# A change to a kernel

A Trainium2 kernel in raw Bass. Each change is traced through the code before it is run; then its result is given, and at the end why.

## The inputs

From the reference program:

~~~python
D_MODEL = 1024
BATCH = 1
SEQ = 512
DEPTH = 1
DEC_BATCH = 8
DEC_SEQ = 1
PAST_LEN = 4096
PAGE_SIZE = 128
HEAD_DIM = 64
NSA_HEADS = 8
NSA_KV_HEADS = 2
NSA_GROUP = NSA_HEADS // NSA_KV_HEADS
NSA_WIDTH = NSA_HEADS * HEAD_DIM
CMP_BLOCK = 32
CMP_STRIDE = 16
CMP_UNITS = CMP_BLOCK // CMP_STRIDE
SEL_BLOCK = 64
N_SELECT = 16
WINDOW = 512
DIFF_HEADS = 8
DIFF_QK_DIM = 32
DIFF_V_DIM = 2 * DIFF_QK_DIM
DIFF_WIDTH = DIFF_HEADS * DIFF_V_DIM
MIX_WIDTH = NSA_WIDTH + DIFF_WIDTH
KV_COLS = 2 * NSA_KV_HEADS * HEAD_DIM
DIFF_QK_COLS = DIFF_HEADS * 2 * DIFF_QK_DIM
PROJ_COLS = NSA_WIDTH + 3 * KV_COLS + 3 * NSA_HEADS + NSA_WIDTH + 2 * DIFF_QK_COLS + 2 * DIFF_WIDTH
ROPE_THETA = 500000.0
ROT_FRACTION = 4
Q_BLOCK = 128
NSA_Q_BLOCK = 64
NORM_EPS = 1e-6
NEG_INF = -1e30
FORCE_SCORE = 1e9
kernel_name = 'hymba_nsa_diffattn_decode_step'
~~~

The reference program's inputs, by name, type and shape:

~~~text
x_prompt: float32 [1, 512, 1024]
x_sample: float32 [8, 1, 1024]
cache_nsa_cmp_kv: float32 [1, 320, 128, 2, 2, 64]
cache_nsa_sel_kv: float32 [1, 320, 128, 2, 2, 64]
cache_diff_k: float32 [1, 320, 128, 8, 2, 32]
cache_diff_v: float32 [1, 320, 128, 8, 64]
state_nsa_win_kv: float32 [1, 8, 512, 2, 2, 64]
page_table: int32 [8, 32]
norm_w: float32 [1, 1024]
w_in: float32 [1, 1024, 3864]
nsa_q_norm: float32 [1, 64]
nsa_kc_norm: float32 [1, 64]
nsa_ks_norm: float32 [1, 64]
nsa_kw_norm: float32 [1, 64]
cmp_pos_k: float32 [1, 32, 64]
cmp_w1_k: float32 [1, 32, 64, 64]
cmp_w2_k: float32 [1, 64, 64]
cmp_pos_v: float32 [1, 32, 64]
cmp_w1_v: float32 [1, 32, 64, 64]
cmp_w2_v: float32 [1, 64, 64]
diff_q_norm: float32 [1, 32]
diff_k_norm: float32 [1, 32]
lambda_q1: float32 [1, 32]
lambda_k1: float32 [1, 32]
lambda_q2: float32 [1, 32]
lambda_k2: float32 [1, 32]
diff_out_norm: float32 [1, 64]
w_out: float32 [1, 1024, 1024]
~~~

## The kernel

This version passes the check below. Parts that the changes do not touch are left out, as marked.

~~~python
import numpy as np
import concourse.bass as bass
from concourse import mybir
from contextlib import ExitStack
F32 = mybir.dt.float32
I32 = mybir.dt.int32
ALU = mybir.AluOpType
ACT = mybir.ActivationFunctionType
AX = mybir.AxisListType
P = 128
D_MODEL, SEQ, DEC = 1024, 512, 8
PAST, PAGE, N_POOL = 4096, 128, 320
PAGES = PAST // PAGE
HD, NH, NKV, GRP = 64, 8, 2, 4
DH, DQ, DV = 8, 32, 64
KC = D_MODEL // P
TILES = SEQ // P
CHUNK, NCHUNK = 512, 8
COLS = CHUNK * NCHUNK
LP = 8
UNITS = PAST // 16
NCMP = UNITS - 1
P_UNITS = SEQ // 16
P_NCMP = P_UNITS - 1
N_CAND = 62
N_TOP = 13
SP_SLOTS = 8
# ... lines 28 to 31 left out
C_QD, C_KD, C_QN = 0, 512, 1024
C_KS, C_KW, C_VS, C_VW = 1536, 1664, 1792, 1920
C_KVC, C_G, C_PAD, C_ZN, C_ZD, C_VD = 2048, 2304, 2328, 2560, 3072, 3584
# ... lines 35 to 37 left out
def const_table():
# ... lines 39 to 62 left out
    par = (row // 4) % 2
# ... lines 64 to 75 left out
    of, bg = row // 16, row % 16
# ... lines 77 to 79 left out
    add = np.where(cand < N_CAND, 2 * ((cand + 1) % 2) + (bg % 2)[:, None], 0)
# ... lines 81 to 85 left out
    at, cols = 0, []
# ... lines 87 to 92 left out
def laid_out(x):
    f = np.ascontiguousarray
    z = np.zeros
    n_pool = x["cache_nsa_cmp_kv"].shape[1]
# ... lines 97 to 103 left out
    w = np.concatenate([q_d, k_d, by_rgd(q_n), kv_s[:, :P], kv_w[:, :P], kv_s[:, P:], kv_w[:, P:],
                        kv_c, g_n, z((D_MODEL, 232), w.dtype), by_rgd(z_n), z_d, v_d], axis=1)
    w_out = x["w_out"][0]
    w_out = np.concatenate([by_rgd(w_out[:512].T).T, w_out[512:]], axis=0)
# ... lines 108 to 116 stand in the diff
    cand = np.arange(64).reshape(8, 8)
    by_block = np.where(cand < N_CAND, table[:, np.minimum((cand + 1) // 2, PAGES - 1)], 0).transpose(1, 0, 2)
    fixed = np.where(np.arange(8)[:, None, None] == 0, table[:, [0, PAGES - 1, 0]][None], 0)
    pages_bg = np.repeat(np.concatenate([by_block, fixed], axis=2), NKV, axis=1).reshape(P, 11)
# ... lines 121 to 127 left out
    return {
# ... lines 129 to 131 left out
        "norm_w": f(np.concatenate([x["norm_w"][0].reshape(KC, P).T, np.tile(x["diff_out_norm"][0], 2)[:, None]], axis=1)),
        "x_nat": f(xs),
        "x_t": f(xs.T.reshape(KC, P, SEQ + DEC).transpose(1, 0, 2)),
        "w_in": f(w.reshape(KC, P, NCHUNK, CHUNK).transpose(2, 1, 0, 3).reshape(NCHUNK, P, KC * CHUNK)),
# ... lines 136 to 143 stand in the diff
        "win_kt": f(win[:, :, 0].reshape(DEC, SEQ, P).transpose(2, 0, 1)),
        "win_v": f(win[:, :, 1].reshape(DEC, 4, P, P).transpose(2, 0, 1, 3)),
        "win_nat": f(win.reshape(DEC, SEQ, 256)),
        "pages": f(x["page_table"].astype(np.int32).reshape(1, DEC * PAGES)),
        "pages_bg": f(pages_bg.astype(np.int32)),
    }
def program(nc, src, dst):
    ctx = ExitStack()
    with ctx:
        def sb(name, shape, dt=F32):
            return ctx.enter_context(nc.sbuf_tensor(name, shape, dt))
        def sem(name):
            return ctx.enter_context(nc.semaphore(name))
        consts = sb("consts", [P, src["consts"].shape[1]])
# ... lines 158 to 172 stand in the diff
        o_parts = sb("o_parts", [P, 3, DEC, GRP])
        o_diff = sb("o_diff", [P, 4, DEC])
        spread = sb("spread", [P, 256])
        pages_bg = sb("pages_bg", [P, 11], I32)
        ones = sb("ones", [P, 1])
        work = sb("work", [P, 160])
        picked = sb("picked", [P, 96])
# ... lines 180 to 184 left out
        small8 = sb("small8", [P, 2048])
        banks = ctx.enter_context(nc.psum_tensor("banks", [P, 8, 512], F32))
        xt_flat = xt[:, :, :].rearrange("p k n -> p (k n)")
        def const(name):
            at, n = CONST_COLS[name]
# ... lines 190 to 195 stand in the diff
        k_ring = ring[:, 0:8192].rearrange("p (s g n) -> p s g n", s=4, g=4)
        w_ring = ring[:, 8192:16384].rearrange("p (s k n) -> p s k n", s=2, k=KC)
        sel_kv = ring[:, 8192:16384].rearrange("p (q s n) -> p q s n", q=8, s=SP_SLOTS)
        x_tok = ring[:, 0:4096].rearrange("p (t n) -> p t n", t=TILES)
# ... lines 200 to 207 stand in the diff
        probs_t = small8[:, :].rearrange("p (g n) -> p g n", g=PAGES)
        kc_n = xn[:, 0:2048].rearrange("p (b n) -> p b n", b=DEC)
# ... lines 210 to 215 stand in the diff
        p_cmp = xn[0:64, 0:256]
# ... lines 217 to 224 left out
        cmp_rows, win_rows = xn[:, 1720:1976], xn[:, 0:256]
# ... lines 226 to 234 stand in the diff
        own_a = small[0:DEC, 40:48]
        gates, new_gates = proj[:, :, C_G:C_G + 24], sample[:, C_G:C_G + 24]
        out_stats = stats[0:DEC, TILES, 0:DH]
        p_rows = proj[:, :, C_KVC:C_G].rearrange("p t (u n) -> p t u n", u=8)
        w1_again = proj[:, :, C_VD:COLS]
# ... lines 240 to 257 left out
        def v_own(half):
# ... lines 259 to 265 stand in the diff
        w_out = ring[:, 8192:16384].rearrange("p (k n) -> p k n", k=KC)
# ... lines 267 to 269 left out
        S = {}
        def s(name):
            if name not in S:
                S[name] = sem(name)
            return S[name]
# ... lines 275 to 281 left out
        def bc(ap, n, at):
# ... lines 283 to 290 stand in the diff
        PICK_AT, NORM_AT, Y_AT = 65, 45, (53, 56, 61, 64)
# ... lines 292 to 338 left out
        def page_dmas(eng, kind, cache, at, to, done):
# ... lines 340 to 342 left out
            for g, pg in enumerate(numbers):
                rows = cache[bass.ds(pg, 1), :, :].rearrange("o p n -> (o p) n")
# ... lines 345 to 352 left out
        def sel_ranked(eng, kind, q, first, last, done="sel_in"):
# ... lines 354 to 359 left out
        def sel_fixed(eng, kind, b, done="sel_in"):
            halves = src["sel_cache"][:, :, :].rearrange("(a h g) k n -> a h k g n", h=2, g=2)
            for t in range(2):
# ... lines 363 to 365 left out
                eng.dma_start(sel_kv[64 * t:64 * t + 64, 2 * (b % 4):2 * (b % 4) + 2, 0, :],
                              halves[bass.ds(at, 1), t, :, :, :].rearrange("o k g n -> (o k) g n")).then_inc(s(done), 16)
# ... lines 368 to 372 left out
        def _(sp):
# ... lines 374 to 380 left out
            def load_v(v):
                if v < 4:
                    sp.wait_ge(s("k_used"), K_STEPS - 3 + v)
# ... lines 384 to 386 left out
            sp.dma_start(norm_w[:, :], src["norm_w"][:, :]).then_inc(s("norm_w_in"), 16)
            for k in range(KC):
                sp.dma_start(xt[:, k, :], src["x_t"][:, k, :]).then_inc(s(f"first_in{k}"), 16)
                sp.dma_start(w_ring[:, 0, k, :], src["w_in"][0, :, CHUNK * k:CHUNK * k + CHUNK]).then_inc(s(f"first_in{k}"), 16)
            sp.dma_start(pages[:, :], src["pages"][:, :]).then_inc(s("pages_in"), 16)
            sp.dma_start(x_tok, src["x_nat"][0:SEQ, :].rearrange("(t p) n -> p t n", p=P)).then_inc(s("x_tok_in"), 16)
# ... lines 393 to 399 stand in the diff
            sp.dma_start(params[:, :], src["params"][:, :].partition_broadcast(P).rearrange("p o n -> p (o n)")).then_inc(s("consts_in"), 16)
# ... lines 401 to 403 left out
            sp.wait_ge(s("pre_ready"), 1)
            load_cmp(sp, mybir.EngineType.SP, 2)
            sp.wait_ge(s("pre_ready"), 2)
# ... lines 407 to 411 left out
            for b in range(2, DEC):
                if b < DEC - 1:
                    sp.wait_ge(s("pre_ready"), b + 1)
# ... lines 415 to 420 left out
                if b in (3, 5, 6):
                    c = {3: 3, 5: 4, 6: 5}[b]
                    sp.wait_ge(s("proj_ready"), 4 * (c - 1))
# ... lines 424 to 434 stand in the diff
                load_k(n)
# ... lines 436 to 440 left out
            for v in range(64):
# ... lines 442 to 456 left out
                if v in (W_OUT_AT, W_OUT_AT + 2):
# ... lines 458 to 460 left out
                    sp.dma_start(w_out[:, :, 512 * c:512 * c + 512], src["w_out"][:, :, 512 * c:512 * c + 512]).then_inc(s(f"w_out_in{c}"), 16)
# ... lines 462 to 481 left out
        def _(pe):
            mm, tr = nc.tensor.matmul, nc.tensor.transpose
# ... lines 484 to 491 left out
            def new_projection(c):
# ... lines 493 to 496 left out
                for m in range(2):
                    for j in range(4):
# ... lines 499 to 528 stand in the diff
                if t == 0:
# ... lines 530 to 535 left out
            def k_step(n):
# ... lines 537 to 543 left out
                for j in range(4):
                    last = mm(banks[32 * j:32 * j + 32, 6 + i % 2, :], q_blk[:, j, b, :],
                              k_ring[:, n % 4, :, P * j:P * j + P], start=b == 0, stop=b == DEC - 1,
                              tile_position=(0, 32 * j))
# ... lines 548 to 568 left out
            pe.wait_ge(s("w1_in"), 48)
# ... lines 570 to 579 stand in the diff
# ... lines 580 to 582 left out
# ... lines 583 to 588 stand in the diff
            second_layer(1)
            for b in range(2, DEC):
                at = K_TURN * (b - 2)
# ... lines 592 to 597 stand in the diff
# ... lines 598 to 613 left out
            for i in range(16):
# ... lines 615 to 621 left out
                if i == 0:
                    pe.wait_ge(s("pre_ready"), DEC)
# ... lines 624 to 679 left out
                if i == 7:
# ... lines 681 to 684 left out
                    mm(banks[0:1, 2, 0:2 * P], ones[:, 0:1], spread[:, :], start=True, stop=True).then_inc(s("index_spread"), 1)
                    turn_blocks("kd2")
                    turn_blocks("kd3")
                if i == 8:
# ... lines 689 to 713 stand in the diff
# ... lines 714 to 788 left out
            def scores_of(j):
# ... lines 790 to 795 left out
                for c in range(2):
                    if kind < 2:
                        at, q, k, rows = 64 * kind + 32 * c, C_QD + P * r, C_KD + P * r, 32
                    else:
                        at, q, k, rows = 64 * c, C_QN + P * r, (C_KS, C_KW)[kind - 2], 64
# ... lines 801 to 818 left out
            def values(m):
# ... lines 820 to 828 left out
                for k in range(keys):
                    c0 = P if k == keys - 1 else 0
                    for h in range(2):
                        mm(banks[64 * h:64 * h + 64, 6, c0:256], proj[:, k, C_VD + P * r + 64 * h:C_VD + P * r + 64 * h + 64],
                                  p_turned_d(h)[:, k, c0:256], start=k == 0, stop=k == keys - 1, tile_position=(0, 64 * h),
                           skip_group_check=True)
                for br, at in ((0, C_VS), (1, C_VW)):
                    for k in range(keys):
                        c0 = P if k == keys - 1 else 0
                        for g in range(2):
                            mm(banks[64 * g:64 * g + 64, 6, 256 + c0:512], proj[:, k, at + 64 * g:at + 64 * g + 64],
                               p_turned_n[:, 2 * br + g, k, c0:256], start=br + k == 0, stop=False, tile_position=(0, 64 * g),
                               skip_group_check=True)
                for g in range(2):
                    last = mm(banks[64 * g:64 * g + 64, 6, 256:512].rearrange("p (t n) -> p t n", t=2), p_vc_block(r)[:, 64 * g:64 * g + 64],
                              proj[:, 2 * tp:2 * tp + 2, C_KVC + P * g:C_KVC + P * g + P], start=False, stop=True,
                              tile_position=(0, 64 * g), skip_group_check=True)
# ... lines 846 to 907 left out
            def sel_turn_max(n):
                pe.wait_ge(s("sel_vector"), sel_step(n, "sel_row_max"))
                mm(banks[64:65, 6, 0:64], small[0:64, 0:1], ident[0:64, 0:64], start=True, stop=True,
                   tile_position=(0, 64)).then_inc(s("sel_tensor"), 1)
            def sel_turn_back(n):
                pe.wait_ge(s("sel_vector"), sel_step(n, "sel_max_paired"))
                mm(banks[64:128, 6, 64:65], sel_line[0:1, 0:64], ones[0:1, 0:1], start=True, stop=True,
                   tile_position=(0, 64)).then_inc(s("sel_tensor"), 1)
            def sel_sums(n):
                pe.wait_ge(s("sel_exps"), n + 1)
                mm(banks[64:128, 6, 72:73], const("pair")[0:64, 0:64], small[0:64, 2:3], start=True, stop=True,
                   tile_position=(0, 64)).then_inc(s("sel_tensor"), 1)
# ... lines 920 to 1029 left out
        def _(act):
            A = nc.scalar.activation
# ... lines 1032 to 1035 left out
            A(x_new, x_new, ACT.Square, accum_out=x_rs[0:DEC, TILES:TILES + 1]).then_inc(s("x_squared"), 1)
            act.wait_ge(s("x_means"), 1)
            A(x_rs[:, :], x_rs[:, :], ACT.Sqrt).then_inc(s("x_roots"), 1)
            def keep_tile(n):
# ... lines 1040 to 1043 left out
                of = banks[:, FIRST_BANKS[t] if c == 0 else 3 + n % 2, 0:width(c)]
                last = A(proj[:, t, c * CHUNK:c * CHUNK + width(c)], of, ACT.Copy, scale=x_rs[:, t:t + 1])
                if 20 <= n < 28:
# ... lines 1047 to 1049 left out
                        act.wait_ge(s("z_done"), n - 21)
# ... lines 1051 to 1066 stand in the diff
                act.wait_ge(s("turned"), n + 1)
                if name[:2] == "kc":
                    h = int(name[2:])
                    A(proj[:, h, C_ZD:C_ZD + 512], of, ACT.Copy).then_inc(s("turned_kept"), 1)
                elif name[:2] == "kv":
                    act.wait_ge(s("turned"), turn_number("kv1") + 1)
                    act.wait_ge(s("p_cmp_stored"), 16)
                    kv = int(name[2:])
# ... lines 1075 to 1079 left out
                else:
# ... lines 1081 to 1084 left out
                    A(turn_home(name), of.rearrange("p (t n) -> p t n", t=TILES), ACT.Copy).then_inc(s("turned_kept"), 1)
            def roots(c):
                at, n = ((0, 16), (16, 16), (32, 8), (40, 4))[c]
                act.wait_ge(s("head_means"), c + 1)
                A(stats[:, 0:TILES, at:at + n], stats[:, 0:TILES, at:at + n], ACT.Sqrt).then_inc(s("head_roots"), 1)
# ... lines 1090 to 1093 left out
            A(stats[0:DEC, TILES, 0:16], stats[0:DEC, TILES, 0:16], ACT.Sqrt).then_inc(s("new_roots"), 1)
# ... lines 1095 to 1118 left out
            for i in range(16):
# ... lines 1120 to 1122 left out
                if i == 1:
# ... lines 1124 to 1126 left out
                    A(kc_stats[:, 0:32], kc_stats[:, 0:32], ACT.Sqrt).then_inc(s("kc_roots"), 1)
# ... lines 1128 to 1147 left out
                    keep_turn("kd3")
# ... lines 1149 to 1158 stand in the diff
                    keep_turn("qn2")
                    keep_turn("qn3")
                    act.wait_ge(s("p_kc_means"), 1)
                    A(kc_stats[0:32, 32:34], kc_stats[0:32, 32:34], ACT.Sqrt).then_inc(s("p_kc_roots"), 1)
                if i == 11:
                    keep_turn("ks")
                    keep_turn("kw")
                    A(gates, gates, ACT.Exp, scale=-1.0).then_inc(s("gate_exps"), 1)
                if i == 12:
                    act.wait_ge(s("win_vector"), step("win_max"))
                    act.wait_ge(s("k_used"), K_STEPS)
                    A(p_win, banks[0:64, 2, :], ACT.Exp, bias=work[0:64, 146:147], accum_out=work[0:64, 147:148]).then_inc(s("win_exps"), 1)
                    act.wait_ge(s("diff_max"), 1)
                    A(scores, scores, ACT.Exp, bias=work[:, 144:145], accum_out=work[:, 145:146]).then_inc(s("diff_exps"), 1)
                    act.wait_ge(s("c_centred"), 1)
                    A(c_exp, banks[:, 6:8, :].rearrange("p g (t n) -> p g t n", t=TILES), ACT.Exp).then_inc(s("c_exps"), 1)
# ... lines 1175 to 1177 left out
                if i == 14:
                    act.wait_ge(s("c_turned"), 1)
                    for g in range(2):
                        A(proj[:, :, C_KVC + P * g:C_KVC + P * g + P], banks[:, 6 + g, :].rearrange("p (t n) -> p t n", t=TILES),
                          ACT.Copy).then_inc(s("c_turned_kept"), 1)
                    keep_turn("z4")
                    keep_turn("z5")
                    for h in range(4):
                        act.wait_ge(s("probs_turned"), h + 1)
                        A(probs_t[:, 8 * h:8 * h + 8, :].rearrange("p g n -> p (g n)"), banks[:, 6 + h % 2, :], ACT.Copy).then_inc(s("probs_kept"), 1)
# ... lines 1188 to 1209 left out
            def keep_b0(j):
                r, tp, t, kind, n = duo(j)
                act.wait_ge(s("turned_p"), j + 1)
                to = p_turned_d(0) if kind == 0 else p_turned_n[:, 2 * (kind - 2), :, :]
# ... lines 1214 to 1267 left out
        def _(dve):
# ... lines 1269 to 1279 left out
            HEADS = ((0, 16, DQ, Q_SCALE_D, ((0, 16, 0),)), (16, 16, DQ, None, ((0, 16, 32),)),
# ... lines 1281 to 1291 left out
            def norm_heads(of, st, c, tmp, rows, table):
                at, n, d, _, weights = HEADS[c]
# ... lines 1294 to 1302 left out
            def invert(st, c):
                at, n, _, scale, _ = HEADS[c]
# ... lines 1305 to 1321 left out
            V.memset(stats[:, :, :], 1.0)
# ... lines 1323 to 1330 stand in the diff
                dve.wait_ge(s(f"first_in{k}"), 32)
# ... lines 1332 to 1335 left out
            dve.wait_ge(s("x_roots"), 1)
# ... lines 1337 to 1342 stand in the diff
            def sum_new(c):
                to, rs = sample[:, c * CHUNK:c * CHUNK + width(c)], x_rs[0:DEC, TILES:TILES + 1]
                dve.wait_ge(s("new_proj_ready"), c + 1)
                L(V.tensor_scalar(to, banks[0:DEC, 5, 0:width(c)], rs, None, ALU.mult))
                for i in range(1, 4):
                    last = V.scalar_tensor_tensor(to, banks[32 * i:32 * i + DEC, 5, 0:width(c)], rs, to, ALU.mult, ALU.add)
                    if i < 3:
                        L(last)
                last.then_inc(s("new_proj_used"), 1)
# ... lines 1352 to 1359 left out
            dve.wait_ge(s("new_roots"), 1)
# ... lines 1361 to 1382 stand in the diff
                    dve.wait_ge(s("pre_ready"), DEC)
# ... lines 1384 to 1411 stand in the diff
                last = mean_squares(sample[:, :], new_st, c, new_tmp)
# ... lines 1413 to 1416 left out
            for c in (1, 2, 3):
                invert(new_st, c)
                last = norm_heads(sample[:, :], new_st, c, new_tmp, DEC, rope[:, TILES, :])
# ... lines 1420 to 1435 stand in the diff
            kc_v = kc_n.rearrange("p (t b) (h d) -> p t (b h) d", t=TILES, d=HD)
            kc_sq = kc_tmp.rearrange("p t (h d) -> p t h d", d=HD)
            kc_st = kc_stats[:, 0:32].rearrange("p (t h) -> p t h", t=TILES)
            dve.wait_ge(s("rows_kept"), DEC)
            L(V.tensor_tensor(kc_sq, kc_v, kc_v, ALU.mult))
            L(V.tensor_reduce(kc_st, kc_sq, AX.X, ALU.add))
            V.tensor_scalar(kc_stats[:, 0:32], kc_stats[:, 0:32], 1.0 / HD, EPS, ALU.mult, ALU.add).then_inc(s("kc_means"), 1)
# ... lines 1443 to 1450 left out
            for nt in range(2):
                for g in range(2):
                    x = kc_tiles[:, nt, :, g, :]
                    last = rotate(x, ropec[:, nt, :], 8, DEC, P, t1, t2)
# ... lines 1455 to 1460 stand in the diff
            sum_new(5)
            dve.wait_ge(s("turned"), turn_number("kc3") + 1)
            norm_of(2, norm_tmp)
            def silu_z(n):
                c, t = n // TILES, n % TILES
                e, z = z_tmp[:, n % 2, :], proj[:, t, c * CHUNK:(c + 1) * CHUNK]
                dve.wait_ge(s("proj_kept"), n + 1)
                L(V.tensor_scalar(e, e, 1.0, None, ALU.add))
                L(V.reciprocal(e, e))
                V.tensor_tensor(z, z, e, ALU.mult).then_inc(s("z_done"), 1)
            dve.wait_ge(s("cmp_tensor"), step("cmp_scored"))
            V.tensor_reduce(small[0:64, 62:63], banks[0:64, 2, 0:NCMP], AX.X, ALU.max, negate=True).then_inc(s("cmp_vector"), 1)
            dve.wait_ge(s("own_scored"), 1)
            V.tensor_copy(scores[:, PAST:PAST + 1], banks[:, 5, 0:1]).then_inc(s("own_read"), 1)
            L(V.memset(p_cmp[:, NCMP:256], 0.0))
            dve.wait_ge(s("cmp_exps"), 1)
# ... lines 1477 to 1483 stand in the diff
            dve.wait_ge(s("cmp_tensor"), step("cmp_probs_turned"))
            L(V.tensor_copy(p_cmp_t, banks[:, 2, 256:384].rearrange("p (n m) -> p n m", n=2)))
            L(V.tensor_reduce(group_one.rearrange("p n m -> p (n m)"), p_cmp_t.rearrange("p n (m r) -> p (n m) r", r=GRP),
# ... lines 1487 to 1511 left out
            for par in range(2):
                one = slot_row.rearrange("p (m t) -> p t m", t=2)[:, par, :]
                last = V.tensor_tensor(spread[:, P * par:P * par + P].rearrange("p (q m) -> p q m", m=SP_SLOTS),
                                       bc(one, 16, 1), const("eye16").unsqueeze(2).broadcast_to([P, 16, SP_SLOTS]), ALU.mult)
            last.then_inc(s("rows_spread"), 1)
# ... lines 1517 to 1522 stand in the diff
            V.tensor_copy(to[:, :, 0:N_TOP:2], turned_ids[:, 0, :, 1:SP_SLOTS])
            V.tensor_copy(to[:, :, 1:N_TOP:2], turned_ids[:, 1, :, 1:SP_SLOTS - 1]).then_inc(s("index_ready"), 1)
            dve.wait_ge(s("cmp_tensor"), step("cmp_out"))
# ... lines 1526 to 1538 stand in the diff
            dve.wait_ge(s("p_rows_ready"), 1)
            L(V.tensor_copy(p_kc, banks[0:32, 5, 0:P]))
            for r in range(GRP):
# ... lines 1542 to 1545 left out
            V.tensor_scalar(kc_stats[0:32, 32:34], kc_stats[0:32, 32:34], 1.0 / HD, EPS, ALU.mult, ALU.add).then_inc(s("p_kc_means"), 1)
# ... lines 1547 to 1549 left out
            L(V.tensor_tensor(kc2, kc2, kc_stats[0:32, 32:34].unsqueeze(2).broadcast_to([32, 2, HD]), ALU.mult))
            L(V.tensor_tensor(kc2, kc2, bc(params[0:32, 256:320], 2, 1), ALU.mult))
# ... lines 1552 to 1560 stand in the diff
            dve.wait_ge(s("c_scored"), 1)
            by_tile = banks[:, 6:8, :].rearrange("p g (t r n) -> p g t r n", t=TILES, r=GRP)
            for g in range(2):
                last = V.tensor_tensor(by_tile[:, g, :, :, :], by_tile[:, g, :, :, :],
                                       bc(const("cmpneg").rearrange("p (t n) -> p t n", t=TILES), GRP, 2), ALU.add)
            L(last)
            heads = banks[:, 6:8, :].rearrange("p g (m n) -> p g m n", n=32)
# ... lines 1568 to 1575 stand in the diff
            dve.wait_ge(s("gate_exps"), 1)
# ... lines 1577 to 1623 left out
            def mask_max(j):
                r, tp, t, kind, n = duo(j)
                dve.wait_ge(s("scored"), j + 1)
                both = banks[:, 2 * (j % 2):2 * (j % 2) + 2, :]
# ... lines 1628 to 1630 left out
            def scale(j):
# ... lines 1632 to 1645 left out
            def keep_b1(j):
                r, tp, t, kind, n = duo(j)
                dve.wait_ge(s("turned_p"), j + 1)
                to = p_turned_d(1) if kind == 1 else p_turned_n[:, 2 * (kind - 2) + 1, :, :]
# ... lines 1650 to 1657 left out
            def add_v(b):
                dve.wait_ge(s("v_used"), 8 * b + 8)
                own, to = own_b[:, b % 4:b % 4 + 1], v_own(b // 4)
# ... lines 1661 to 1665 left out
            def keep_v():
                dve.wait_ge(s("v_picked"), 1)
                for half in range(2):
                    for h in range(2):
                        of = banks[64 * h:64 * h + 64, 7, 32 * half:32 * half + 32].rearrange("p (m b h) -> p h m b", m=4, b=4)
# ... lines 1671 to 1675 left out
            def gate(half, r):
# ... lines 1677 to 1679 left out
                of = spread_at(half, r).rearrange("p (t n) -> p t n", t=2)
# ... lines 1681 to 1684 left out
            def sel_place(n):
# ... lines 1686 to 1688 left out
                for g in range(2):
                    to = sel_kv[64:128, :, SP_SLOTS - 1, 0].rearrange("p (b h) -> p h b", h=2)[:, g, :]
# ... lines 1691 to 1877 left out
    src = {k: nc.dram_tensor(f"in_{k}", a.shape, mybir.dt.from_np(a.dtype), kind="ExternalInput").ap() for k, a in arrays.items()}
# ... lines 1879 to 1894 left out
~~~

## The check

Each version is built for the chip and then run in the instruction-level simulator with its race detector on. The run must end, and the outputs must be finite and agree with the reference within bounds. A version can fail by a data race, a semaphore race, a deadlock, NaN or inf, wrong values, a read of memory that it has not written, or a refusal by the build. The simulator fills memory that was never written with NaN and refuses most reads of bytes that still belong to an earlier tile. The race detector takes semaphore waits and drains, with what follows from them, as order. Queue order serves between TensorE's matmuls and transposes, except in the row-tile case below; on another engine it does not order a compute instruction's write after an earlier compute instruction's read, whatever the distance. It also counts as data races, when nothing orders them, two engines on one PSUM bank and 32-partition quadrant, reads included; two matmuls from different row tiles of one tiling mode into one bank and quadrant; and two Pool instructions in which different Q7 cores both read or both write the same 16 partitions, the cores being counted from each operand's start partition. A wait on an engine's compute instruction covers its earlier compute instructions. Most reads of SBUF or PSUM bytes last written under another tensor's name are refused, padding included.

## Change 1, to the kernel above

~~~diff
--- before.py
+++ after.py
@@ -108,9 +108,9 @@
     w1 = np.stack([x["cmp_w1_k"][0], x["cmp_w1_v"][0]])
     pos = np.stack([x["cmp_pos_k"][0], x["cmp_pos_v"][0]])
     w2 = np.stack([x["cmp_w2_k"][0], x["cmp_w2_v"][0]])
-    w2b = z((2, 2, 64, 2, 64), w2.dtype)
-    w2b[:, 0, :, 0], w2b[:, 1, :, 1] = w2, w2
-    cmp_kv = x["cache_nsa_cmp_kv"][0].reshape(n_pool, 8, LP, 2, 2, NKV, HD)
+    w2b = z((2, 64, 2, 64), w2.dtype)
+    w2b[0, :, 0], w2b[1, :, 1] = w2[0], w2[1]
+    cmp_kv = x["cache_nsa_cmp_kv"][0].reshape(n_pool, 4, 2, LP, 2, 2, NKV, HD)
     sel = x["cache_nsa_sel_kv"][0].reshape(n_pool, 2, 64, 2, NKV, HD)
     sel = np.stack([sel[:, :, :, 0].transpose(0, 1, 3, 4, 2), sel[:, :, :, 1].transpose(0, 1, 3, 2, 4)], axis=4)
     table = x["page_table"].astype(np.int32)
@@ -136,8 +136,8 @@
         "w_out": f(w_out.reshape(KC, P, D_MODEL).transpose(1, 0, 2)),
         "w1": f(w1.reshape(2, 2, LP, 2, HD, HD).transpose(3, 4, 0, 1, 2, 5).reshape(P, 2, 2, LP, HD)),
         "cmp_pos": f(pos.reshape(2, 2, LP, 2, HD).transpose(3, 4, 0, 1, 2).reshape(P, 2, 2, LP)),
-        "w2": f(w2b.transpose(1, 2, 0, 3, 4).reshape(P, 2, P)),
-        "cmp_cache": f(cmp_kv.transpose(0, 3, 6, 4, 5, 2, 1).reshape(n_pool, P, 256)),
+        "w2": f(w2b.reshape(P, P)),
+        "cmp_cache": f(cmp_kv.transpose(0, 4, 7, 5, 3, 2, 1, 6).reshape(n_pool, P, 256)),
         "sel_cache": f(sel.reshape(n_pool * 2 * NKV, 64, P)),
         "dk_cache": f(dk.transpose(0, 3, 2, 1).reshape(n_pool, P, 512)),
         "dv_cache": f(x["cache_diff_v"][0].reshape(n_pool, PAGE, 512)),
@@ -158,15 +158,14 @@
         params = sb("params", [P, 512])
         norm_w = sb("norm_w", [P, KC + 1])
         att = sb("att", [P, 64])
-        w2 = sb("w2", [P, 2, P])
+        w2 = sb("w2", [P, P])
         pages = sb("pages", [1, DEC * PAGES], I32)
         stats = sb("stats", [P, TILES + 1, N_STAT])
         kc_stats = sb("kc_stats", [P, 34])
         x_rs = sb("x_rs", [P, TILES + 1])
         small = sb("small", [P, 64])
-        bias = sb("bias", [P, 2, 2])
-        q_nsa = sb("q_nsa", [P, DEC, 64])
-        q_sel = sb("q_sel", [P, 16, 32])
+        bias = sb("bias", [P, 2])
+        q_both = sb("q_both", [P, 1024])
         k_new = sb("k_new", [P, 6, DEC])
         ids = sb("ids", [1, 16 * N_TOP], I32)
         sample = sb("sample", [DEC, COLS])
@@ -190,6 +189,9 @@
             return consts[:, at:at + n]
         d_weights, own_rows, own_weights = work[:, 0:64], work[:, 64:72], work[:, 72:80]
         lam_work = work[:, 80:144]
+        w1_sum = q_both[:, :].rearrange("p (k l e) -> p k l e", k=2, l=LP)
+        q_nsa = q_both[:, 0:512].rearrange("p (b n) -> p b n", b=DEC)
+        q_sel = q_both[:, 512:1024].rearrange("p (q n) -> p q n", q=16)
         ident = const("ident")
         rope = const("rope").rearrange("p (t n) -> p t n", t=TILES + 1)
         ropec = const("ropec").rearrange("p (t n) -> p t n", t=2)
@@ -200,8 +202,8 @@
         x_new = ring[0:DEC, 4096:5120]
         cmp_home = {0: proj[:, :, C_KVC:COLS], 1: ring[:, 0:8192].rearrange("p (t n) -> p t n", t=TILES)}
         w1 = wide[:, 2048:4096].rearrange("p (k h l e) -> p k h l e", k=2, h=2, l=LP)
-        hid = small8[:, 1024:1536].rearrange("p (k n) -> p k n", k=2)
-        sig = small8[:, 1536:2048].rearrange("p (k n) -> p k n", k=2)
+        hid = small8[:, 1024:1536].rearrange("p (g n) -> p g n", g=2)
+        sig = small8[:, 1536:2048].rearrange("p (g n) -> p g n", g=2)
         cmp_pos = small8[:, 1024:1056].rearrange("p (k h l) -> p k h l", k=2, h=2)
         q_blk = small8[:, 0:1024].rearrange("p (j b n) -> p j b n", j=4, b=DEC)
         z_tmp = small8[:, 1024:2048].rearrange("p (u n) -> p u n", u=2)
@@ -210,6 +212,7 @@
         vc_n = xn[:, 2048:4096].rearrange("p (b n) -> p b n", b=DEC)
         kc_tmp = proj[:, :, C_VD:COLS]
         scores = wide[:, 0:PAST + 1]
+        p_pre = banks[:, 5, 256:384].rearrange("p (g n) -> p g n", g=2)[:, :, 1:1 + P_NCMP]
         def kc_t(b):
             at = C_ZD + 256 * (b % 2)
             return proj[:, b // 2, at:at + 256]
@@ -226,9 +229,9 @@
         pos_w1 = xn[:, 0:2048].rearrange("p (k h l e) -> p k h l e", k=2, h=2, l=LP)
         pos_sum = xn[:, 2048:2176].rearrange("p (k e) -> p k e", k=2)
         p_kc_t, block_row = picked[:, 0:32], small[:, 4:15]
-        p_hid = picked[:, 32:96].rearrange("p (k n) -> p k n", k=2)
+        p_hid = picked[:, 32:96].rearrange("p (g n) -> p g n", g=2)
         p_kc, p_tmp = spread[0:32, 0:128], spread[0:32, 128:256].rearrange("p (h d) -> p h d", d=HD)
-        p_sig = spread[:, 128:192].rearrange("p (k n) -> p k n", k=2)
+        p_sig = spread[:, 128:192].rearrange("p (g n) -> p g n", g=2)
         p_turn = spread[0:32, 192:256].rearrange("p (u h n) -> p u h n", u=2, h=2)
         p_win = small8[0:64, 0:512]
         p_win_t = spread[:, :].rearrange("p (k m) -> p k m", k=4)
@@ -259,7 +262,7 @@
             return xt_flat[:, 2048 + 512 * half:2048 + 512 * half + 512]
         own_b, out_scale, head_rows = att[:, 53:57], squares(0), params[:, 384:512]
         head_cols = const("blk64")[:, 48:80]
-        p_sel = q_nsa[0:64, :, :].rearrange("p b n -> p (b n)")
+        p_sel = q_both[0:64, 0:512]
         p_sel_t = spread[:, :].rearrange("p (m n) -> p m n", m=SP_SLOTS)
         sel_line = work[0:1, 80:144]
         sel_rows = (work[:, 0:64], picked[:, 0:64])
@@ -283,8 +286,8 @@
             return ap.unsqueeze(at).broadcast_to(list(ap.shape[:at]) + [n] + list(ap.shape[at:]))
         CHUNKS = NCHUNK
         FIRST_BANKS = (3, 4, 6, 7)
-        K_STEPS, K_TURN, K_LAST = 64, 6, 4
-        K_LATE = (2, 2, 2, 2, 3, 3, 3, 2, 3, 3, 3, 2)
+        K_STEPS, K_TURN, K_LAST = 64, 5, 5
+        K_LATE = (2, 2, 2, 2, 3, 3, 3, 3, 3, 3, 3, 3, 2)
         V_EARLY = 2
         DUOS, SETS = 64, 8
         SEL_AT = (13, 37)
@@ -393,7 +396,7 @@
             sp.dma_start(x_new, src["x_nat"][SEQ:SEQ + DEC, :]).then_inc(s("x_tok_in"), 16)
             sp.dma_start(w1, src["w1"][:, :, :, :, :]).then_inc(s("w1_in"), 16)
             sp.dma_start(cmp_pos, src["cmp_pos"][:, :, :, :]).then_inc(s("w1_in"), 16)
-            sp.dma_start(w2[:, :, :], src["w2"][:, :, :]).then_inc(s("w1_in"), 16)
+            sp.dma_start(w2[:, :], src["w2"][:, :]).then_inc(s("w1_in"), 16)
             sp.wait_ge(s("pages_in"), 16)
             load_cmp(sp, mybir.EngineType.SP, 0)
             sp.dma_start(consts[:, :], src["consts"][:, :]).then_inc(s("consts_in"), 16)
@@ -424,11 +427,11 @@
                     sp.wait_ge(s("new_proj_ready"), c - 1)
                     load_w(c)
             for n in range(K_TURN * 5 + K_LAST + 4, K_STEPS):
-                if n == 45:
+                if n == 41:
                     sp.wait_ge(s("proj_ready"), 20)
                     sp.wait_ge(s("new_proj_ready"), 5)
                     load_w(6)
-                if n == 56:
+                if n == 53:
                     sp.wait_ge(s("proj_ready"), 24)
                     sp.wait_ge(s("new_proj_ready"), 6)
                     load_w(7)
@@ -499,30 +502,35 @@
                         last = mm(banks[32 * j:32 * j + DEC, 5, 0:width(c)], xt[:, j + 4 * m, SEQ:SEQ + DEC],
                                   w_ring[:, c % 2, j + 4 * m, 0:width(c)], start=m == 0, stop=m == 1, tile_position=(0, 32 * j))
                 last.then_inc(s("new_proj_ready"), 1)
+            def cmp_rows_of(b):
+                return cmp_home[int(b == 1)].rearrange("p t (b k l q x) -> p k l q t b x", b=8, k=2, l=LP, q=2)
+            def first_product(b, bank, at, weights, parity):
+                for lp in range(LP):
+                    for kv in range(2):
+                        to = banks[64 * kv:64 * kv + 64, bank, at:at + 256].rearrange("p (t b x) -> p t b x", t=TILES, b=8)
+                        last = mm(to, weights[:, kv, lp, :], cmp_rows_of(b)[:, kv, lp, parity, :, :, :], start=lp == 0, stop=lp == LP - 1,
+                                  tile_position=(0, 64 * kv), skip_group_check=True)
+                return last
             def first_layer(b):
                 if b == 1:
                     pe.wait_ge(s("cmp_in_ring"), 16 * PAGES)
                 else:
                     pe.wait_ge(s("cmp_in"), 16 * PAGES * max(b, 1))
                 if b > 0:
-                    pe.wait_ge(s("hid_ready"), b)
-                rows = cmp_home[int(b == 1)].rearrange("p t (g k h l n) -> p k h l t g n", g=8, k=2, h=2, l=LP)
-                for kv in range(2):
-                    for lp in range(LP):
-                        for half in range(2):
-                            for g in range(2):
-                                to = banks[64 * g:64 * g + 64, kv, 1 - half:1 - half + UNITS].rearrange("p (t b n) -> p t b n", t=TILES, b=8)
-                                last = mm(to, w1[:, kv, half, lp, :], rows[:, kv, g, lp, :, :, :], start=lp + half == 0,
-                                          stop=lp == LP - 1 and half == 1, tile_position=(0, 64 * g), skip_group_check=True)
-                last.then_inc(s("pre_ready"), 1)
+                    pe.wait_ge(s("pre_kept"), b)
+                first_product(b, 0, 0, w1[:, :, 1, :, :], 0).then_inc(s("even_done"), 1)
+                first_product(b, 1, 0, w1[:, :, 0, :, :], 1).then_inc(s("odd_done"), 1)
+            def first_sums(b):
+                pe.wait_ge(s("units_summed"), b + 1)
+                first_product(b, 0, 256, w1_sum, 0).then_inc(s("pre_ready"), 1)
             def second_layer(b):
                 pe.wait_ge(s("hid_ready"), b + 1)
                 if b > 0:
                     pe.wait_ge(s("rows_kept"), b)
-                for kv in range(2):
+                for g in range(2):
                     for nt in range(2):
-                        last = mm(banks[:, 2, 256 * kv + P * nt:256 * kv + P * nt + P], hid[:, kv, P * nt:P * nt + P],
-                                  w2[:, kv, :], start=True, stop=True)
+                        last = mm(banks[:, 2, 256 * g + P * nt:256 * g + P * nt + P], hid[:, g, P * nt:P * nt + P],
+                                  w2[:, :], start=True, stop=True)
                 last.then_inc(s("rows_ready"), 1)
             def tile(n):
                 c, t = n // TILES, n % TILES
@@ -570,10 +578,10 @@
             first_layer(0)
             pe.wait_ge(s("pos_summed"), 1)
             for kv in range(2):
-                for g in range(2):
-                    last = mm(banks[64 * g:64 * g + 64, 2, kv:kv + 1], pos_sum[:, kv, :], ones[:, 0:1],
-                              start=True, stop=True, tile_position=(0, 64 * g))
+                last = mm(banks[64 * kv:64 * kv + 64, 2, 0:1], pos_sum[:, kv, :], ones[:, 0:1],
+                          start=True, stop=True, tile_position=(0, 64 * kv))
             last.then_inc(s("bias_ready"), 1)
+            first_sums(0)
             pe.wait_ge(s("new_normed"), 1)
             pe.wait_ge(s("consts_in"), 32)
             pe.wait_ge(s("new_proj_used"), 1)
@@ -583,6 +591,7 @@
             tile(4)
             first_layer(1)
             second_layer(0)
+            first_sums(1)
             pe.wait_ge(s("q_placed"), 1)
             new_projection(1)
             tile(5)
@@ -592,6 +601,7 @@
                 first_layer(b)
                 for n in range(at, at + 2):
                     k_step(n)
+                first_sums(b)
                 if b < DEC - 1:
                     if b in (3, 5):
                         new_projection(b // 2 + 1)
@@ -689,25 +699,27 @@
                     pe.wait_ge(s("turned_kept"), turn_number("kv1") + 1)
                     pe.wait_ge(s("w1_again_in"), 16)
                     pe.wait_ge(s("new_proj_used"), 7)
-                    for kv in range(2):
-                        for lp in range(LP):
-                            for half in range(2):
-                                for g in range(2):
-                                    at = 256 + 64 * kv + 1 - half
-                                    last = mm(banks[64 * g:64 * g + 64, 5, at:at + P_UNITS].rearrange("p (t u) -> p t u", t=TILES),
-                                              w1_again[:, 2 * kv + half, HD * lp:HD * lp + HD], p_rows[:, :, :, 16 * kv + 8 * g + lp],
-                                              start=lp + half == 0, stop=lp == LP - 1 and half == 1, tile_position=(0, 64 * g),
-                                              skip_group_check=True)
+                    for lp in range(LP):
+                        for half in range(2):
+                            for kv in range(2):
+                                to = banks[64 * kv:64 * kv + 64, 5, 256:384].rearrange("p (g n) -> p g n", g=2)[:, :, 1 - half:1 - half + P_UNITS]
+                                rows = p_rows[:, :, :, 16 * kv:16 * kv + 16].rearrange("p t u (g l) -> p l g t u", g=2)[:, lp, :, :, :]
+                                last = mm(to.rearrange("p g (t u) -> p g t u", t=TILES),
+                                          w1_again[:, 2 * kv + half, HD * lp:HD * lp + HD], rows,
+                                          start=lp + half == 0, stop=lp == LP - 1 and half == 1, tile_position=(0, 64 * kv),
+                                          skip_group_check=True)
                     last.then_inc(s("p_compressed"), 1)
                     pe.wait_ge(s("normed"), 3)
                     turn_blocks("qn0")
                     turn_blocks("qn1")
                 if i == 9:
                     pe.wait_ge(s("p_hid"), 1)
-                    mm(banks[0:32, 5, 0:P], p_hid[:, 0, :], w2[:, 0, :], start=True, stop=True, tile_position=(0, 0))
-                    for r in range(GRP):
-                        last = mm(banks[32 * r:32 * r + 32, 5, P:2 * P], p_hid[:, 1, :], w2[:, 1, :], start=True, stop=True,
-                                  tile_position=(0, 32 * r))
+                    for g in range(2):
+                        mm(banks[0:32, 5, HD * g:HD * g + HD], p_hid[:, g, :], w2[:, 0:HD], start=True, stop=True, tile_position=(0, 0))
+                    for g in range(2):
+                        for r in range(GRP):
+                            last = mm(banks[32 * r:32 * r + 32, 5, P + HD * g:P + HD * g + HD], p_hid[:, g, :], w2[:, HD:P],
+                                      start=True, stop=True, tile_position=(0, 32 * r))
                     last.then_inc(s("p_rows_ready"), 1)
                     turn_blocks("qn2")
                     turn_blocks("qn3")
@@ -1051,16 +1063,13 @@
                     last = A(z_tmp[:, n % 2, :], of, ACT.Exp, scale=neg_rs[:, t:t + 1])
                 last.then_inc(s("proj_kept"), 1)
             def sigmoids(b):
-                act.wait_ge(s("pre_ready"), b + 1)
-                if b > 0:
-                    act.wait_ge(s("hid_ready"), b)
-                for kv in range(2):
-                    last = A(sig[:, kv, 0:NCMP], banks[:, kv, 1:1 + NCMP], ACT.Exp, bias=bias[:, 1, kv:kv + 1], scale=-1.0)
-                last.then_inc(s("exps_ready"), 1)
+                act.wait_ge(s("pre_kept"), b + 1)
+                A(sig[:, :, 0:NCMP], hid[:, :, 0:NCMP], ACT.Exp, bias=bias[:, 1:2], scale=-1.0).then_inc(s("exps_ready"), 1)
             def keep_rows(b):
                 act.wait_ge(s("rows_ready"), b + 1)
-                A(kc_n[:, b, :], banks[:, 2, 0:256], ACT.Copy)
-                A(vc_n[:, b, :], banks[:, 2, 256:512], ACT.Copy).then_inc(s("rows_kept"), 1)
+                of = banks[:, 2, :].rearrange("p (g n k d) -> p k n g d", g=2, n=2, k=2)
+                A(kc_n[:, b, :].rearrange("p (n g d) -> p n g d", n=2, g=2), of[:, 0, :, :, :], ACT.Copy)
+                A(vc_n[:, b, :].rearrange("p (n g d) -> p n g d", n=2, g=2), of[:, 1, :, :, :], ACT.Copy).then_inc(s("rows_kept"), 1)
             def keep_turn(name):
                 n = turn_number(name)
                 of = banks[:, n % 2, :]
@@ -1149,10 +1158,7 @@
                 if i == 8:
                     act.wait_ge(s("p_compressed"), 1)
                     act.wait_ge(s("index_ready"), 1)
-                    for kv in range(2):
-                        last = A(p_sig[:, kv, 0:P_NCMP], banks[:, 5, 257 + 64 * kv:257 + 64 * kv + P_NCMP], ACT.Exp,
-                                 bias=bias[:, 1, kv:kv + 1], scale=-1.0)
-                    last.then_inc(s("p_exps"), 1)
+                    A(p_sig[:, :, 0:P_NCMP], p_pre, ACT.Exp, bias=bias[:, 1:2], scale=-1.0).then_inc(s("p_exps"), 1)
                     keep_turn("qn0")
                     keep_turn("qn1")
                 if i == 9:
@@ -1323,8 +1329,6 @@
             V.memset(kc_stats[:, :], 1.0).then_inc(s("stats_cleared"), 1)
             V.memset(ones[:, :], 1.0)
             V.memset(eps_col, EPS)
-            V.memset(q_nsa[:, :, :], 0.0)
-            V.memset(q_sel[:, :, :], 0.0)
             V.memset(q_blk, 0.0)
             dve.wait_ge(s("norm_w_in"), 16)
             for k in range(KC):
@@ -1337,6 +1341,7 @@
             L(V.reciprocal(x_rs[:, :], x_rs[:, :]))
             V.tensor_scalar(neg_rs, x_rs[:, 0:TILES], -1.0, None, ALU.mult).then_inc(s("x_rs_ready"), 1)
             dve.wait_ge(s("w1_in"), 48)
+            V.tensor_tensor(w1_sum, w1[:, :, 0, :, :], w1[:, :, 1, :, :], ALU.add)
             L(V.tensor_tensor(pos_w1.rearrange("p k h l e -> p (k h l) e"), w1.rearrange("p k h l e -> p (k h l) e"),
                               cmp_pos.rearrange("p k h l -> p (k h l)").unsqueeze(2).broadcast_to([P, 4 * LP, HD]), ALU.mult))
             V.tensor_reduce(pos_sum, pos_w1.rearrange("p k h l e -> p k e (h l)"), AX.X, ALU.add).then_inc(s("pos_summed"), 1)
@@ -1361,22 +1366,41 @@
             invert(new_st, 0)
             norm_heads(sample[:, :], new_st, 0, new_tmp, DEC, rope[:, TILES, :]).then_inc(s("new_normed"), 1)
             dve.wait_ge(s("bias_ready"), 1)
-            V.tensor_copy(bias[:, 0, :], banks[:, 2, 0:2])
-            L(V.tensor_scalar(bias[:, 1, :], banks[:, 2, 0:2], -1.0, None, ALU.mult))
+            V.tensor_copy(bias[:, 0:1], banks[:, 2, 0:1])
+            L(V.tensor_scalar(bias[:, 1:2], banks[:, 2, 0:1], -1.0, None, ALU.mult))
             V.memset(hid[:, :, NCMP:256], 0.0)
             dve.sem_inc(s("bias_kept"), 1)
-            def hidden(pre, sg, h, n):
+            def hidden(pre, sg, h):
                 L(V.tensor_scalar(sg, sg, 1.0, None, ALU.add))
                 L(V.reciprocal(sg, sg))
-                for kv in range(2):
-                    last = V.scalar_tensor_tensor(h[:, kv, 0:n], pre[kv], bias[:, 0, kv:kv + 1], sg[:, kv, :], ALU.add, ALU.mult)
-                return last
+                return V.scalar_tensor_tensor(h, pre, bias[:, 0:1], sg, ALU.add, ALU.mult)
+            both = sig.rearrange("p g n -> p (g n)")[:, 0:256]
+            def sum_units(b):
+                dve.wait_ge(s("even_done"), b + 1)
+                if b > 0:
+                    dve.wait_ge(s("hid_ready"), b)
+                V.tensor_copy(both, banks[:, 0, 0:256])
+                units = cmp_home[int(b == 1)].rearrange("p t (n q x) -> p q t n x", q=2, x=8)
+                V.tensor_tensor(units[:, 0, :, :, :], units[:, 0, :, :, :], units[:, 1, :, :, :], ALU.add).then_inc(s("units_summed"), 1)
+            def keep_pre(b):
+                to = hid.rearrange("p g (m q) -> p q g m", q=2)
+                odd, whole, even = (x.rearrange("p (m g) -> p g m", g=2) for x in (banks[:, 1, 0:256], banks[:, 0, 256:512], both))
+                dve.wait_ge(s("odd_done"), b + 1)
+                dve.wait_ge(s("units_summed"), b + 1)
+                if b > 0:
+                    dve.wait_ge(s("rows_ready"), b)
+                L(V.tensor_tensor(to[:, 1, :, 0:P - 1], odd[:, :, 0:P - 1], even[:, :, 1:P], ALU.add))
+                L(V.tensor_tensor(both, banks[:, 1, 0:256], both, ALU.add))
+                dve.wait_ge(s("pre_ready"), b + 1)
+                V.tensor_tensor(to[:, 0, :, :], whole, even, ALU.subtract).then_inc(s("pre_kept"), 1)
             def a_hidden(b):
                 dve.wait_ge(s("exps_ready"), b + 1)
-                if b > 0:
-                    dve.wait_ge(s("rows_ready"), b)
-                pre = [banks[:, kv, 1:1 + NCMP] for kv in range(2)]
-                hidden(pre, sig[:, :, 0:NCMP], hid, NCMP).then_inc(s("hid_ready"), 1)
+                h = hid[:, :, 0:NCMP]
+                hidden(h, sig[:, :, 0:NCMP], h).then_inc(s("hid_ready"), 1)
+            def compressed(b):
+                sum_units(b)
+                keep_pre(b)
+                a_hidden(b)
             def keep_scores(i):
                 dve.wait_ge(s("k_used"), 8 * i + 8)
                 if i == 4:
@@ -1384,28 +1408,28 @@
                 V.tensor_copy(wide[:, CHUNK * i:CHUNK * i + CHUNK], banks[:, 6 + i % 2, :]).then_inc(s("scores_kept"), 1)
             early_tmp, late_tmp = proj[:, 0, C_KS:C_KS + CHUNK], small8[:, 1024:1536]
             norm_tmp = xn[:, 1088:1600]
-            a_hidden(0)
+            compressed(0)
             dve.wait_ge(s("new_turned"), 1)
             for cc in range(4):
                 rows = slice(32 * cc, 32 * cc + 32)
                 to = bass.AP(tensor=small8, offset=32 * cc * 2048 + cc, ap=[[2048, 32], [256, 4], [36, 8]])
                 last = V.tensor_copy(to, banks[rows, 5, 0:32].rearrange("p (n b) -> p n b", b=DEC))
             last.then_inc(s("q_placed"), 1)
-            a_hidden(1)
+            compressed(1)
             sum_new(1)
-            a_hidden(2)
+            compressed(2)
             means_of(0, early_tmp)
-            a_hidden(3)
+            compressed(3)
             keep_scores(0)
             norm_of(0, early_tmp)
             sum_new(2)
-            a_hidden(4)
-            keep_scores(1)
+            compressed(4)
             means_of(1, early_tmp)
             norm_of(1, early_tmp)
-            a_hidden(5)
+            compressed(5)
+            keep_scores(1)
             sum_new(3)
-            a_hidden(6)
+            compressed(6)
             keep_scores(2)
             dve.wait_ge(s("new_proj_used"), 4)
             for c in (1, 2, 3):
@@ -1420,16 +1444,16 @@
                 if c < 3:
                     L(last)
             last.then_inc(s("new_normed"), 1)
-            a_hidden(7)
-            keep_scores(3)
+            compressed(7)
+            L(V.memset(q_both[:, :], 0.0))
             dve.wait_ge(s("new_turned"), 2)
             turned = banks[:, 5, 0:80].rearrange("p (n b) -> p n b", b=DEC)
             for g in range(2):
-                to = bass.AP(tensor=q_nsa, offset=64 * g * 512 + 4 * g, ap=[[512, 64], [72, 8], [1, 4]])
+                to = bass.AP(tensor=q_both, offset=64 * g * 1024 + 4 * g, ap=[[1024, 64], [72, 8], [1, 4]])
                 V.tensor_copy(to, turned[64 * g:64 * g + 64, 0:4, :].rearrange("p r b -> p b r"))
                 for par in range(2):
                     for b0 in range(2):
-                        to = bass.AP(tensor=q_sel, offset=64 * par * 512 + 80 * b0 + 40 * g + 4 * par, ap=[[512, 64], [128, 4], [1, 4]])
+                        to = bass.AP(tensor=q_both, offset=64 * par * 1024 + 512 + 80 * b0 + 40 * g + 4 * par, ap=[[1024, 64], [128, 4], [1, 4]])
                         V.tensor_copy(to, turned[64 * g:64 * g + 64, 0:4, :].rearrange("p r (b c) -> p c b r", c=2)[:, b0, :, :])
             V.tensor_copy(k_new[:, :, :], turned[:, 4:10, :]).then_inc(s("q_placed"), 1)
             sum_new(4)
@@ -1455,6 +1479,7 @@
                     if nt + g < 2:
                         L(last)
             last.then_inc(s("kc_normed"), 1)
+            keep_scores(3)
             means_of(2, late_tmp)
             means_of(3, late_tmp)
             keep_scores(4)
@@ -1477,7 +1502,6 @@
             L(V.reciprocal(small[0:64, 63:64], small[0:64, 63:64]))
             V.tensor_scalar(p_cmp, p_cmp, small[0:64, 63:64], None, ALU.mult).then_inc(s("cmp_vector"), 1)
             silu_z(20)
-            keep_scores(5)
             dve.wait_ge(s("pages_bg_in"), 16)
             L(V.tensor_copy(block_row, pages_bg[:, :]))
             L(V.scalar_tensor_tensor(block_row, block_row, 4.0, const("blockadd"), ALU.mult, ALU.add))
@@ -1517,6 +1541,7 @@
             dve.wait_ge(s("rows_spread"), 1)
             dve.sem_inc(s("ranked"), 1)
             silu_z(22)
+            keep_scores(5)
             dve.wait_ge(s("index_spread"), 1)
             turned_ids = banks[0:1, 2, 0:2 * P].rearrange("p (t q m) -> p t q m", t=2, q=16)
             to = ids[:, :].rearrange("p (q n) -> p q n", q=16)
@@ -1526,13 +1551,11 @@
             V.tensor_copy(o_parts[:, 0, :, :], banks[:, 2, 384:416].rearrange("p (b r) -> p b r", r=GRP))
             sum_new(6)
             silu_z(23)
-            keep_scores(6)
             V.memset(p_hid[:, :, P_NCMP:32], 0.0)
             for r in range(GRP):
                 V.memset(p_vc_block(r), 0.0)
             dve.wait_ge(s("p_exps"), 1)
-            pre = [banks[:, 5, 257 + 64 * kv:257 + 64 * kv + P_NCMP] for kv in range(2)]
-            hidden(pre, p_sig[:, :, 0:P_NCMP], p_hid, P_NCMP).then_inc(s("p_hid"), 1)
+            hidden(p_pre, p_sig[:, :, 0:P_NCMP], p_hid[:, :, 0:P_NCMP]).then_inc(s("p_hid"), 1)
             dve.wait_ge(s("win_in"), 16)
             V.tensor_copy(win_kt[:, :, 0], k_new[:, 5, :]).then_inc(s("win_vector"), 1)
             silu_z(24)
@@ -1552,9 +1575,12 @@
             rotate(kc2, ropec[:, 0, :], 8, 2, 32, p_turn[:, 0, :, :], p_turn[:, 1, :, :]).then_inc(s("p_kc_normed"), 1)
             dve.wait_ge(s("p_kc_turned"), 1)
             V.tensor_copy(p_kc_t, banks[:, 5, 448:480]).then_inc(s("p_kc_t_kept"), 1)
+            keep_scores(6)
             silu_z(26)
             dve.wait_ge(s("win_tensor"), step("win_scored"))
             V.tensor_reduce(work[0:64, 146:147], banks[0:64, 2, :], AX.X, ALU.max, negate=True).then_inc(s("win_vector"), 1)
+            silu_z(27)
+            sum_new(7)
             keep_scores(7)
             dve.wait_ge(s("scores_kept"), 8)
             V.tensor_reduce(work[:, 144:145], scores, AX.X, ALU.max, negate=True).then_inc(s("diff_max"), 1)
@@ -1568,8 +1594,6 @@
             c_heads = c_max.rearrange("p (g m) -> p g m", g=2)
             L(V.tensor_reduce(c_heads, heads, AX.X, ALU.max))
             V.tensor_tensor(heads, heads, c_heads.unsqueeze(3).broadcast_to([P, 2, 16, 32]), ALU.subtract).then_inc(s("c_centred"), 1)
-            silu_z(27)
-            sum_new(7)
             dve.wait_ge(s("win_exps"), 1)
             L(V.reciprocal(work[0:64, 147:148], work[0:64, 147:148]))
             V.tensor_scalar(p_win, p_win, work[0:64, 147:148], None, ALU.mult).then_inc(s("win_vector"), 1)
~~~

### Trace

1. The hunks, in order.
- Host: `w2b` becomes one [128,128] matrix, block-diagonal over kv. `cmp_cache` gets a new column order.
- SBUF: `w2` is [P,P] and `bias` is [P,2]. `q_nsa` and `q_sel` merge into `q_both` [P,1024], and `w1_sum` aliases all of it.
- `hid`, `sig`, `p_hid` and `p_sig` are indexed by g. `p_pre` is a view of bank 5, columns 256:384. `p_sel` is a view of `q_both`.
- `K_TURN, K_LAST = 5, 5`, with a new `K_LATE`. `load_w(6)` and `load_w(7)` move to n = 41 and 53.
- PE: `first_product` writes banks 0 and 1, and `first_sums` writes bank 0, columns 256:512. New semaphores are `even_done`, `odd_done`, `units_summed` and `pre_kept`. `second_layer` is now split by g, and the bias matmul and the prompt path's first product by kv.
- ACT: `sigmoids` reads `hid` from SBUF after `pre_kept`. `keep_rows` regroups bank 2.
- DVE: the early memsets of the q tiles go and the `w1_sum` add arrives. `sum_units`, `keep_pre` and `compressed` are new. There is a late memset of `q_both`, and `keep_scores`, `silu_z(27)` and `sum_new(7)` move.

2. K step count. Old: 6·5+4 = 34 early steps and `K_LATE` sums to 30, so 64. New: 5·5+5 = 30 early steps and `K_LATE` is 8+24+2 = 34, so 64 = `K_STEPS`. SP's late loop starts at 34, four slots ahead of step 30, matching the four-slot `k_ring`. The lines that index `K_LATE` are left out.

3. Cache layout. The reshape axes are (pool, 4, 2, LP, 2, 2, NKV, HD): unit pair, unit parity, lp, row parity, kv, g, d. `transpose(0, 4, 7, 5, 3, 2, 1, 6)` puts (row parity, d) on partitions. The columns are kv(2), lp(8), q(2), pair(4), g(2), which is 256. `cmp_rows_of` reads `(b k l q x)` with x = 8 = (pair, g). The 256 output columns are (t, b, pair, g), so m = 128 pairs and g is innermost, as `"p (m g) -> p g m"` expects. The layouts agree.

4. The algebra. Let W0 and W1 be the halves, and E and O the even and odd units.
- Bank 0, 0:256 holds W1·E_m. Bank 1 holds W0·O_m. Bank 0, 256:512 holds (W0+W1)(E_m+O_m).
- Block 2m+1 needs W0·O_m + W1·E_(m+1). This is `odd[:, :, 0:P - 1] + even[:, :, 1:P]`, giving indices 1 to 253.
- Block 2m needs W0·E_m + W1·O_m, which is whole − (W0·O + W1·E). The second add leaves exactly that sum in `both`, giving indices 0 to 254.
- Column 255 keeps its memset, and `NCMP` = 255. The values are right.

5. PSUM flags. kv 0 and kv 1 use partitions 0:64 and 64:128, so different quadrants. `first_sums` starts a group in bank 0 after the even group has stopped. The Trainium skill, PSUM — Partial Sum Buffer, says that a start clears the bits and not the data, so the finished even sums survive. In the prompt path one matmul covers both g, so each quadrant has one group. Half 0 at lp 0 starts it, and half 1 overwrites column 0, where the bit is clear.

6. Bank 0, DVE copy against `first_sums`. `V.tensor_copy(both, banks[:, 0, 0:256])` follows `even_done ≥ b+1`. `first_sums` waits on `units_summed ≥ b+1`, which the next DVE instruction raises, and that wait covers the copy. For b+1, `first_layer` waits on `pre_kept ≥ b+1`, raised by the last DVE reader of banks 0 and 1. Bank 1 is read after `odd_done`. The banks are ordered.

7. `both` and `hid`. For b > 0 the copy into `both` (bytes of `sig`) waits on `hid_ready ≥ b`, and the writes to `hid` wait on `rows_ready ≥ b`. The reads of `even` follow `dve.wait_ge(s("units_summed"), b + 1)`. ACT writes `sig` after `pre_kept`. Each DVE tensor op has at most one PSUM input. These close.

8. `w1_sum`. It is written before the instruction that raises `pos_summed`, and PE waits on `pos_summed` before `first_sums(0)`. The memset of `q_both` follows `compressed(7)`, whose `pre_ready ≥ 8` wait covers PE's last read. `L(...)` orders the memset before the placements, and the name stays `q_both`. Hand-built offsets: the largest in-row column for `q_sel` is 512+80+40+4+384+3 = 1023, inside 1024.

9. The in-place unit add. Is the write into the even units ordered after all their readers? Before the add, `units[:, 0]` is read on PE only by the parity-0 product, which `even_done` covers. The odd product reads `q = 1`, and DVE only reads those bytes. No conflict there.

10. The same add as a reader of `cmp_home`. Is the next DMA into it ordered after this read? SP refills after `sp.wait_ge(s("pre_ready"), b + 1)`, and `pre_ready` now comes from `first_sums`, which follows `units_summed`. For b = 2, `load_cmp(..., 2)` waits on `pre_ready ≥ 1`. The DVE read of the DMA data is ordered through `cmp_in` (`cmp_in_ring` for b = 1) and then `even_done`. The refill is covered.

11. Early cycle, b = 0 and 1.
- PE order: `first_layer(0)`, bias matmul, `first_sums(0)`, which needs `units_summed ≥ 1`.
- PE then runs `pe.wait_ge(s("new_normed"), 1)` and the left-out lines 580 to 582.
- DVE raises `new_normed` and passes `bias_ready` before `compressed(0)`. `bias_ready` precedes `first_sums(0)` on PE, so b = 0 proceeds.
- For b = 1, `sum_units(1)` follows `q_placed`, which needs `new_turned ≥ 1` from lines before `tile(4)`. `keep_pre(1)` needs `rows_ready ≥ 1` from `second_layer(0)`, issued before `first_sums(1)`. No cycle is seen.

12. Moved `keep_scores`. `k_step(n)` writes bank 6 + i%2 with i = n//8. Step 8i should need `scores_kept ≥ i−1`, but the wait lines 537 to 543 are left out. Turn b starts at step 5(b−2).
- `keep_scores(0)` follows `compressed(3)` and needs `k_used ≥ 8`, so step 7 of turn 3 (steps 5 to 9), after `first_sums(3)`. It is needed at step 16, in turn 5.
- `keep_scores(1)` needs step 15, the first of turn 5, and sits after `compressed(5)`. It is needed at step 24, the end of turn 6.
- `keep_scores(2)` follows `compressed(6)` and needs step 23 of turn 6. It precedes `compressed(7)` on DVE, and step 23 precedes `first_layer(7)` on PE.
- `keep_scores(3)` needs step 31, late loop i = 0, and is needed at step 40. Cumulative late counts are 32, 34, 36, 38, 41, so step 40 falls at i = 4. It follows `kc_normed`.
- `keep_scores(4)` needs step 39, at i = 4. It precedes `cmp_scored`, whose PE position is left out.
- `keep_scores(5)` needs step 47, at i = 7, and comes before the `index_spread` wait, also at i = 7. It is needed at step 56, i = 10.
- `keep_scores(6)` needs step 55 at i = 9 and `keep_scores(7)` needs step 63 at i = 12. No printed line closes a cycle.

13. `wide[:, 2048:4096]` holds `w1`. `keep_scores(4)` has its `pre_ready ≥ DEC` wait, and `first_sums(7)` follows the last `w1` read on PE. `tensor_tensor(w1_sum, ...)` reads `w1` early and is covered by later waits.

14. SP. `load_w(6)` at n = 41 blocks until `proj_ready ≥ 20` and `new_proj_ready ≥ 5`. PE can then reach step 40, in i = 4. The old n = 45 let PE reach step 44, in old i = 4 (cumulative 36, 38, 40, 42, 45). For n = 53, step 52 falls at i = 8, against i = 7 for the old step 55 (cumulative 48, 51, 53, 56 puts it at i = 8). The positions match the new pacing.

15. Weighing. The algebra, layouts, bank order and aliasing all close on printed lines. The riskiest new access is the in-place add on `cmp_home` with the bank 0 reuse, closed by `dve.wait_ge(s("even_done"), b + 1)` and `pe.wait_ge(s("units_summed"), b + 1)`. The remaining exposure is a deadlock from the moved `keep_scores` against left-out PE lines. The forecast is a pass.

Verdict before the run: it passes the check (chance of passing: 62 in 100).

### Result

The version passed the check. It also gave the right result on a Trainium2 chip.

## Why change 1 passed

A near version failed with a data race:

~~~text
RaceCondition: Single-core race (core 0)
WRITE(small8) without proper synchronization with prior op READ(small8) which is DVE instruction #49, but this WRITE is only synchronized with DVE instructions through #48.
[cut]
~~~

From that version to this one:

~~~diff
--- before.py
+++ after.py
@@ -1378,4 +1378,6 @@
             def sum_units(b):
                 dve.wait_ge(s("even_done"), b + 1)
+                if b > 0:
+                    dve.wait_ge(s("hid_ready"), b)
                 V.tensor_copy(both, banks[:, 0, 0:256])
                 units = cmp_home[int(b == 1)].rearrange("p t (n q x) -> p q t n x", q=2, x=8)
@@ -1444,5 +1446,5 @@
             last.then_inc(s("new_normed"), 1)
             compressed(7)
-            V.memset(q_both[:, :], 0.0)
+            L(V.memset(q_both[:, :], 0.0))
             dve.wait_ge(s("new_turned"), 2)
             turned = banks[:, 5, 0:80].rearrange("p (n b) -> p n b", b=DEC)
~~~

The tightest place is `both`, the scratch of the new path. It is `sig` flattened, so `small8[:, 1536:1792]`, the bytes of `sig[:, 0, :]`. `hidden` ends with `V.scalar_tensor_tensor(h, pre, bias[:, 0:1], sg, ALU.add, ALU.mult)`, which reads `sig` on VectorE and raises `hid_ready`. `sum_units` of the next b overwrites those bytes on the same engine with `V.tensor_copy(both, banks[:, 0, 0:256])`.

The rule comes from the check: outside TensorE, queue order does not order a compute instruction's write after an earlier compute instruction's read. At b = 1 the wait on `even_done` does not help. `first_layer(1)` waits on `pre_kept ≥ 1`, which is raised three DVE instructions before that read, and on PE it stands before `second_layer(0)`, which waits on `hid_ready`.

The closing line is `dve.wait_ge(s("hid_ready"), b)` in `sum_units`. The near version lacks it, and its message names a write to `small8` synchronised only through DVE #48 while the read is #49. The message does not name the pair. The other differing line, `L(V.memset(q_both[:, :], 0.0))`, touches `q_both`, not `small8`, and the copy into `both` is the only write to `small8` that the added wait newly orders. The trip is likely b = 1, the copy of `sum_units(1)` against the last instruction of `a_hidden(0)`: `L(V.reciprocal(sg, sg))` covers up to the instruction just before that read, matching the gap of one.

In the kernel before the change no copy into `both` existed; `sigmoids` held the `hid_ready` wait for ScalarE's write of `sig`. Whether the unordered form harms a chip: not run.

The trace in hindsight. Step 7 decided it: "the copy into `both` (bytes of `sig`) waits on `hid_ready ≥ b`". Step 15 ranked other accesses as riskiest and omitted this wait.

Step 14 is false in "against i = 7 for the old step 55". The old cumulative counts are 36, 38, 40, 42, 45, 48, 51, 53, 56, so step 55 falls at i = 8, as the step's own bracket gives.

Steps 2, 11, 12 and 14 rested on left-out lines: the mapping of `K_LATE` to i and the waits in `k_step` were assumed. Steps 7 and 8 assumed what `L` does. The pass settles the deadlock doubt over the moved `keep_scores` and `load_w`, and the layouts and algebra.

To carry over. When a change reuses an existing buffer as VectorE scratch, find the last VectorE read of those bytes in the previous trip. Check that a semaphore wait before the new write covers that very instruction, not an earlier one.
